# A change to a kernel

A Trainium2 kernel in Tile for eight cores. Each change is traced through the code before it is run; then its result is given, and at the end why.

## The inputs

From the reference program:

~~~python
D_MODEL = 1024
BATCH = 1
SEQ = 1024
DEPTH = 1
N_META = 16
EPS = 1e-6
MLA_HEADS = 8
Q_LORA_RANK = 384
KV_LORA_RANK = 256
QK_NOPE_DIM = 128
QK_ROPE_DIM = 64
V_HEAD_DIM = 128
MLA_WIDTH = MLA_HEADS * V_HEAD_DIM
ROPE_THETA = 10000.0
Q_BLOCK = 128
HGRN_KEY_DIM = 128
HGRN_HEADS = D_MODEL // HGRN_KEY_DIM
HGRN_VAL_DIM = D_MODEL // HGRN_HEADS
HGRN_K_WIDTH = HGRN_HEADS * HGRN_KEY_DIM
HGRN_V_WIDTH = HGRN_HEADS * HGRN_VAL_DIM
CHUNK = 64
SUB_CHUNK = 16
N_SUB = CHUNK // SUB_CHUNK
HGRN_PAD = CHUNK - N_META
D_FF = -(-8 * D_MODEL // (3 * 256)) * 256
IN_SIZES = [Q_LORA_RANK, KV_LORA_RANK, QK_ROPE_DIM,
            HGRN_K_WIDTH, HGRN_K_WIDTH, HGRN_K_WIDTH, HGRN_V_WIDTH, HGRN_V_WIDTH,
            D_MODEL, D_MODEL]
IN_WIDTH = int(sum(IN_SIZES))
IN_SPLIT = [int(v) for v in np.cumsum(IN_SIZES)[:-1]]
kernel_name = "hybrid_mla_hgrn2_gated_encoder"
_drawn_inputs = setup_float32
def setup_float32(seed: int = 0) -> dict:
    key = jax.random.key(0)
    ks = jax.random.split(key, 20)
    f32 = jnp.float32
    nrm = lambda k, shape, fan_in: jax.random.normal(k, shape, f32) * fan_in ** -0.5
    gain = lambda k, shape: 1.0 + 0.02 * jax.random.normal(k, shape, f32)
    return {
        "x": jax.random.normal(ks[0], (BATCH, SEQ, D_MODEL), f32),
        "meta_tokens": jax.random.normal(ks[1], (N_META, D_MODEL), f32),
        "g_mix_pre": gain(ks[2], (DEPTH, D_MODEL)),
        "w_in": nrm(ks[3], (DEPTH, D_MODEL, IN_WIDTH), D_MODEL),
        "g_cq": gain(ks[4], (DEPTH, Q_LORA_RANK)),
        "g_ckv": gain(ks[5], (DEPTH, KV_LORA_RANK)),
        "w_uq": nrm(ks[6], (DEPTH, Q_LORA_RANK, MLA_HEADS * (QK_NOPE_DIM + QK_ROPE_DIM)), Q_LORA_RANK),
        "w_ukv": nrm(ks[7], (DEPTH, KV_LORA_RANK, MLA_HEADS * (QK_NOPE_DIM + V_HEAD_DIM)), KV_LORA_RANK),
        "lb_logits": 0.1 * jax.random.normal(ks[8], (DEPTH + 1, 2, HGRN_K_WIDTH), f32),
        "g_hgrn": gain(ks[9], (DEPTH, HGRN_VAL_DIM)),
        "w_o": nrm(ks[10], (DEPTH, D_MODEL, D_MODEL), D_MODEL),
        "g_mix_post": gain(ks[11], (DEPTH, D_MODEL)),
        "g_ffn_pre": gain(ks[12], (DEPTH, D_MODEL)),
        "w_gate": nrm(ks[13], (DEPTH, D_MODEL, D_FF), D_MODEL),
        "w_up": nrm(ks[14], (DEPTH, D_MODEL, D_FF), D_MODEL),
        "w_down": nrm(ks[15], (DEPTH, D_FF, D_MODEL), D_FF),
        "g_ffn_post": gain(ks[16], (DEPTH, D_MODEL)),
    }
def setup_float32(seed=0):
    import zlib
    import numpy as np
    out = dict(_drawn_inputs(seed))
    spreads = {}
    factors = {'meta_tokens': 2.798,
     'g_cq': 8.0,
     'g_ckv': 8.0,
     'lb_logits': 22.475,
     'g_hgrn': 25.128,
     'g_mix_post': 3.428,
     'g_ffn_pre': 3.474,
     'g_ffn_post': 17.473}
    for name, (base, spread) in spreads.items():
        noise = np.random.default_rng([zlib.crc32(name.encode()), seed]).standard_normal(out[name].shape)
        drawn = base * np.exp(spread * noise) if base else spread * noise
        out[name] = __import__('jax').numpy.asarray(drawn.astype(out[name].dtype))
    for name, factor in factors.items():
        out[name] = (out[name] * factor).astype(out[name].dtype)
    return out
def setup_inputs():
    return {k: jnp.asarray(v).astype(jnp.bfloat16) for k, v in setup_float32(0).items()}
~~~

## The kernel

This version passes the check below. Parts that the changes do not touch are left out, as marked.

~~~python
import numpy as np
import concourse.bass as bass
from concourse import mybir
from concourse.kernels.custom_comms.mesh import (
    tile_mesh_allgather_device,
    tile_mesh_alltoall_device,
)
from concourse.libnrt import (
    PhysicalAddress,
    get_dma_mask_from_physical,
    logical_to_physical_core_id,
)
BF = mybir.dt.bfloat16
F32 = mybir.dt.float32
U8 = mybir.dt.uint8
HF = mybir.dt.float16
AF = mybir.ActivationFunctionType
OP = mybir.AluOpType
AX = mybir.AxisListType
GROUPS = [list(range(8))]
L, T, M = 1040, 1024, 16
D = 1024
DFF = 2816
EPS = 1e-6
NJ = 8
SCALE = 192.0 ** -0.5
ALL = ("core_a", "core_b", "hbm")
def input_shard_spec():
    return {"w_uq": (None, None, ALL), "w_ukv": (None, None, ALL), "lb_logits": (None, None, ALL)}
def _tables():
    inv = 10000.0 ** (-np.arange(0, 64, 2, dtype=np.float32) / 64)
    ang = np.arange(L, dtype=np.float32)[:, None] * inv[None, :].astype(np.float32)
    cos, sin = np.cos(ang).T, np.sin(ang).T
    return np.concatenate([cos, cos, -sin, sin], axis=0).astype(np.float32)
def _bytes(shape, dt):
    n = int(np.prod(shape[1:])) * {BF: 2, HF: 2, F32: 4, U8: 1}[dt]
    return (n + 31) // 32 * 32
class Region:
    def __init__(self, pool, base, limit, name):
        self.pool, self.off, self.end, self.name = pool, base, base + limit, name
    def __call__(self, name, shape, dt):
        n = _bytes(shape, dt)
        assert self.off + n <= self.end, (self.name, name, self.off + n - self.end)
        t = self.pool.tile(list(shape), dt, name=name, tag=name, offset=self.off)
        self.off += n
        return t
def kernel(tc, ins, outs):
    nc = tc.nc
    V, S, G, PE, SY = nc.vector, nc.scalar, nc.gpsimd, nc.tensor, nc.sync
# ... lines 50 to 62 left out
    same = (sidx // 32) == (tidx // 32)
    mf = np.tile((same & (sidx <= tidx)).astype(np.uint8), (1, 4))
    mb = np.tile((same & (sidx >= tidx)).astype(np.uint8), (1, 4))
    mask_d = nc.inline_tensor(np.concatenate([mf, mb], axis=1), name="mask_tab")
    with tc.sbuf_pool(name="ar", bufs=1) as pool, tc.psum_pool(name="ps", bufs=1) as psp:
        E0, E_N = 0, 63488
# ... lines 69 to 71 left out
        RE = Region(pool, E0, E_N, "E")
        RH = Region(pool, H0, H_N, "H")
        RR = Region(pool, R0, R_N, "R")
        RC = Region(pool, C0, 212800 - C0, "C")
        turn = {"big": 0, "sml": 0}
        def bank(name, shape, dt, b):
            return psp.tile(list(shape), dt, name=name, tag=name, offset=2048 * b)
        def big(name):
            turn["big"] += 1
            return bank(name, [128, 1024], F32, 2 * (turn["big"] % 3))
        def sml(name, shape, dt):
            turn["sml"] += 1
            return bank(name, shape, dt, 6 + turn["sml"] % 2)
        xt = [None] * NJ
        def load_x(eng, j, n):
            t = RE("x%d" % j, [128, n, 1024], BF)
            eng.dma_start(t[:], x[j * 128:(j + n) * 128, :].rearrange("(b p) d -> p b d", p=128))
            for i in range(n):
                xt[j + i] = t[:, i, :]
        ident = RC("ident", [128, 128], BF)
# ... lines 92 to 108 left out
        def load_head(s):
            SY.dma_start(wh[:, :, s * 128:(s + 1) * 128], w7[:, :, s, bass.ds(pid * 128, 128)])
# ... lines 111 to 135 left out
        wo = RC("wo", [128, 8, 1024], BF)
        SY.dma_start(wo[:], ins["w_o"][0].rearrange("(k p) c -> p k c", p=128))
        hown = RC("hown", [128, 1024], BF)
        SY.dma_start(hown[:], x[bass.ds(pid * 128, 128), :])
        gpost = RC("gpost", [128, 1024], BF)
        SY.dma_start(gpost[:], ins["g_mix_post"][0].partition_broadcast(128))
        gpost2 = RC("gpost2", [128, 1024], BF)
# ... lines 143 to 145 left out
        def load_wg(k):
            wg[k] = pool.tile([128, DFF], BF, name="wg%d" % k, tag="wg%d" % k, offset=E0 + 2 * DFF * k)
            SY.dma_start(wg[k][:], wgs[:, k, :])
# ... lines 149 to 157 left out
        mhalf = RC("mhalf", [128, 8], F32)
# ... lines 159 to 162 left out
        def after(b, a):
            tc.add_manual_dep(b.ins, a.ins.name, nosync, reason="order")
            return b
        def rstd(o, i, eps):
            p, n = o.shape[0], o.shape[1]
            V.tensor_scalar(o, i, eps, None, OP.add)
            G.tensor_tensor(o, o, mhalf[0:p, 0:n], OP.pow)
        junk = RH("junk", [128, 1024], BF)
        junkv = pool.tile([128, 1024], BF, name="junkv", tag="junkv", offset=RH.off + 8256)
# ... lines 172 to 177 left out
        tiles = [(xt[j], 128, M + 128 * j) for j in range(8)] + [(meta_x[:], 16, 0)]
        tps = {}
        def nsq(idx, eng):
            src = tiles[idx][0]
            if eng is S:
                S.activation(junk[:], src, AF.Square, accum_out=ssx[:, idx:idx + 1])
            else:
                V.scalar_tensor_tensor(junkv[:], src, 1.0, src, OP.mult, OP.mult, accum_out=ssx[:, idx:idx + 1])
            G.tensor_scalar(rsx[:, idx:idx + 1], ssx[:, idx:idx + 1], D * EPS, None, OP.add)
            rs_last[0] = G.tensor_tensor(rsx[:, idx:idx + 1], rsx[:, idx:idx + 1], mhalf[:, 0:1], OP.pow)
        rs_last = [None]
        def ntr(idx):
            src, np_, col = tiles[idx]
            dg = dg_[idx % 3]
            V.tensor_scalar(dg[:, 0:np_], identh[:, 0:np_], rsx[:, idx:idx + 1], 32.0, OP.mult, OP.mult)
            tp = big("tp%d" % idx)[:].rearrange("p (k t) -> p k t", k=8)
            for k in range(8):
                PE.matmul(tp[:, k, 0:np_], src[:, k * 128:(k + 1) * 128], dg[:, 0:np_], start=True, stop=True)
            tps[idx] = tp
        def nev(idx, ks=7):
            src, np_, col = tiles[idx]
            tp = tps[idx]
            V.tensor_tensor(hnT[:, 0:ks, col:col + np_], tp[:, 0:ks, 0:np_], gmb[:, 0:ks, :].broadcast_to([128, ks, np_]), OP.mult)
            for k in range(ks, 8):
                S.activation(hnT[:, k, col:col + np_], tp[:, k, 0:np_], AF.Copy, scale=gmix[:, k:k + 1])
# ... lines 203 to 205 left out
        def lb_ops():
            V.tensor_tensor(lbd[:, 0:2], gmix[:, 8:10], gmix[:, 10:12], OP.subtract)
            V.tensor_tensor(lbd[:, 2:4], gmix[:, 10:12], gmix[:, 8:10], OP.subtract)
            S.activation(lb[:], lbd[:], AF.Sigmoid)
            V.tensor_scalar(noml[:], lb[:, 2:4], -1.0, None, OP.mult)
        def proj_m():
            pm = sml("pm", [128, 16], F32)
            for k in range(8):
                PE.matmul(pm[:], wh[:, k, 128:256], hnT[:, k, 0:M], start=(k == 0), stop=(k == 7))
            return lambda: S.activation(sg[0][:, 0:M], pm[:], AF.Sigmoid)
# ... lines 216 to 218 left out
        bm = RH("bm", [128, 16], F32)
        et_ = [RH("et%d" % i, [128, T], BF) for i in range(3)]
        def late(nm):
            o, shp = {"kq1": (wc_off, [128, T]), "th": (wc_off + 2048, [128, 8, 384]), "g1": (wc_off + 8192, [128, 8, 128])}[nm]
            return pool.tile(shp, BF, name="l_" + nm, tag="l_" + nm, offset=E0 + o)
        kk_ = [RR("k0", [128, L], BF), RR("k1", [128, T], BF)]
        qT = RR("qT", [128, T], BF)
        def proj_f(d, h):
            ps = sml("pf%d%d" % (d, h), [128, 512], F32)
            for k in range(8):
                PE.matmul(ps[:], wh[:, k, (1 + d) * 128:(2 + d) * 128], hnT[:, k, M + h * 512:M + (h + 1) * 512],
                          start=(k == 0), stop=(k == 7))
            o = (M if d == 0 else 0) + h * 512
            return lambda: S.activation(sg[d][:, o:o + 512], ps[:], AF.Sigmoid)
        ET = mybir.EngineType
        with tc.manual_schedule(engines={ET.PE, ET.Activation, ET.DVE, ET.Pool}):
            nsq(0, S)
            nsq(1, V)
# ... lines 237 to 275 left out
        for d in range(2):
            V.tensor_scalar(kk_[d][:], sg[d][:], noml[:, d:d + 1], lb[:, 2 + d:3 + d], OP.mult, OP.add)
        for d in range(2):
            ln_last = after(S.activation(sg[d][:], sg[d][:], AF.Ln, scale=lb[:, 2 + d:3 + d], bias=lb[:, d:d + 1]), sig_last)
# ... lines 280 to 282 left out
        after(G.tensor_copy(wuq[:, :, 224:256], wuq[:, :, 128:160]), pow_last)
        g2_ps = sml("g2_ps", [128, 14], BF)
        PE.transpose(g2_ps[:, 0:13], vec2[:, :], ident[0:13, 0:13])
        gc = RC("gc", [128, 5], F32)
        V.tensor_scalar(gc[:, 0:3], g2_ps[:, 0:3], float(384.0 ** 0.5), None, OP.mult)
        V.tensor_scalar(gc[:, 3:5], g2_ps[:, 3:5], 16.0, None, OP.mult)
        gffT = RC("gffT", [128, 8], F32)
        V.tensor_copy(gffT[:], g2_ps[:, 5:13])
        hT = RR("hT", [128, 8, 144], HF)
        V.tensor_copy(hT[:, :, 0:128], hnT[:, :, bass.ds(pid * 128 + M, 128)])
        V.tensor_copy(hT[:, :, 128:144], hnT[:, :, 0:M])
        pc = big("pc")
        pcs = [pc[:, 0:144], pc[:, 144:288], pc[:, 288:432], pc[:, 512:656], pc[:, 656:800], pc[:, 800:944]]
        for c in range(6):
            for k in range(8):
                PE.matmul(pcs[c], wc[:, k, c * 128:(c + 1) * 128], hT[:, k, :], start=(k == 0), stop=(k == 7))
        sqc = RR("sqc", [128, 5, 144], BF)
        S.activation(sqc[:, 0:3, :], pc[:, 0:432].rearrange("p (c t) -> p c t", c=3), AF.Square)
        S.activation(sqc[:, 3:5, :], pc[:, 512:800].rearrange("p (c t) -> p c t", c=2), AF.Square)
        ssc = sml("ssc", [128, 2, 144], F32)
        for c in range(3):
            PE.matmul(ssc[:, 0, :], ones[:], sqc[:, c, :], start=(c == 0), stop=(c == 2))
# ... lines 305 to 308 left out
        epc = RC("epc", [128, 2], F32)
        G.memset(epc[:, 0:1], 384 * EPS)
        G.memset(epc[:, 1:2], 256 * EPS)
        for i in range(2):
            ln_last = S.activation(lnc[:, i, :], ssc[:, i, :], AF.Ln, bias=epc[:, i:i + 1])
# ... lines 314 to 319 left out
        for c in range(5):
            r = rsc[:, 0 if c < 3 else 1, :]
            V.scalar_tensor_tensor(mine[:, c, :], pcs[c][:, 0:128], gc[:, c:c + 1], r[:, 0:128], OP.mult, OP.mult)
            if c >= 3:
                V.scalar_tensor_tensor(cmz[:, c - 3, 0:16], pcs[c][:, 128:144], gc[:, c:c + 1], r[:, 128:144], OP.mult, OP.mult)
        rkp = RR("rkp", [128, 144], HF)
        V.tensor_tensor(rkp[:], pcs[5], rk[:], OP.mult)
        pkr = sml("pkr", [128, 144], F32)
        PE.matmul(pkr[:], foldT[:], rkp[:], start=True, stop=True)
        V.tensor_copy(mine[:, 5, :], pkr[:, 0:128])
        V.tensor_copy(krT[:, 0:16], pkr[:, 128:144])
        every = RR("every", [128, 8, 768], HF)
        tile_mesh_allgather_device(tc, every[:], mine[:].rearrange("p c t -> p (c t)"), "R p f -> S p R f", replica_groups=GROUPS)
        pq = big("pq")
        sq_ = late("kq1")
        for h in range(2):
            sl = slice(h * 512, (h + 1) * 512)
            for k in range(8):
                PE.matmul(pq[:, sl], wh[:, k, 0:128], hnT[:, k, M + h * 512:M + (h + 1) * 512], start=(k == 0), stop=(k == 7))
            after(S.activation(sq_[:, sl], pq[:, sl], AF.Tanh, scale=0.5), exp0)
            V.scalar_tensor_tensor(qT[:, sl], sq_[:, sl], 1.0, pq[:, sl], OP.add, OP.mult)
        vT = RR("vT", [128, 8, 128], BF)
        vm = RC("vm", [128, 128], BF)
        th = late("th")
        Gt = RC("Gt", [128, 8, 128], BF)
        tga = RC("tga", [128, 8, 128], BF)
        pvm = sml("pvm", [128, 128], F32)
        for k in range(8):
            PE.matmul(pvm[:], hnT[:, k, 0:128], wh[:, k, 384:512], start=(k == 0), stop=(k == 7))
        V.tensor_copy(vm[:], pvm[:])
        g1 = late("g1")
        def gates(jp):
            ps = big("pg%d" % jp)
            for jj in range(2):
                j = 2 * jp + jj
                p5 = ps[:, jj * 512:(jj + 1) * 512]
                for k in range(8):
                    PE.matmul(p5, hnT[:, k, M + 128 * j:M + 128 * (j + 1)], wh[:, k, 384:896],
                              start=(k == 0), stop=(k == 7))
            p3 = ps[:].rearrange("p (j c) -> p j c", j=2)
            sl = slice(2 * jp, 2 * jp + 2)
            S.activation(vT[:, sl, :], p3[:, :, 0:128], AF.Copy)
            after(S.activation(th[:, sl, :], p3[:, :, 128:512], AF.Tanh, scale=0.5), exp0)
            V.scalar_tensor_tensor(g1[:, sl, :], th[:, sl, 0:128], 1.0, p3[:, :, 128:256], OP.add, OP.mult)
        rst1 = rst[:, :]
        V.tensor_tensor_scan(b_[0][:], rst1, sg[0][:, M:L], 0.0, OP.mult, OP.add)
        V.tensor_tensor_scan(b_[1][:, ::-1], rst1, sg[1][:, ::-1], 0.0, OP.mult, OP.add)
        V.tensor_tensor_scan(bm[:], ones[:, 0:16], sg[0][:, 0:M], 0.0, OP.mult, OP.add)
        dm = RH("dm", [128, 16], F32)
        V.tensor_scalar(dm[:], bm[:], -1.0, bm[:, 15:16], OP.mult, OP.add)
        em = RH("em", [128, 16], BF)
        after(S.activation(em[:], dm[:], AF.Exp), exp0)
        ksm = RC("ksm", [128, 128], BF)
        G.memset(ksm[:], 0.0)
        V.tensor_tensor(ksm[:, 0:M], em[:], kk_[0][:, 0:M], OP.mult)
        dt_ = [pool.tile([128, T], F32, name="dt%d" % i, tag="dt%d" % i, offset=sg_off[i]) for i in range(2)]
        cnt = [0, 0]
        def dtmp():
            cnt[0] += 1
            return dt_[cnt[0] % 2]
        def etmp():
            cnt[1] += 1
            return et_[cnt[1] % 3]
        def v4(t):
            return t[:].rearrange("p (n b c) -> p n b c", b=4, c=32)
        def v3(t):
            return t[:].rearrange("p (m c) -> p m c", c=32)
        Asb, kstT, qI, Sbf = [], [], [], []
        Abuf = [RH("A%d" % d, [128, 8, 128], BF) for d in range(2)]
        ktbuf = [RH("kstT%d" % d, [128, 8, 128], BF) for d in range(2)]
        qibuf = [RH("qI%d" % d, [128, T], BF) for d in range(2)]
        shoff = {}
        def SH(nm, d):
            if nm not in shoff:
                shoff[nm] = RH.off
                RH.off += 2048
                assert RH.off <= RH.end
            return pool.tile([128, T], BF, name="%s%d" % (nm, d), tag="%s%d" % (nm, d), offset=shoff[nm])
        dec = []
        def hgrn_dir(d):
            b, k, q = b_[d], kk_[d], qT
            ko = M if d == 0 else 0
            kv = k[:, ko:ko + T]
            mid = 15 if d == 0 else 16
            end = 31 if d == 0 else 0
            order = [0, 1, 2, 3] if d == 0 else [3, 2, 1, 0]
            dr = dtmp()
            V.tensor_tensor(v3(dr), v3(b), v3(b)[:, :, mid:mid + 1].broadcast_to([128, 32, 32]), OP.subtract)
# ... lines 408 to 415 left out
            if d == 0:
                V.tensor_tensor(v4(dp)[:, :, 1:4, :], v4(b)[:, :, 1:4, :], v4(b)[:, :, 0:3, 31:32].broadcast_to([128, 8, 3, 32]), OP.subtract)
                V.tensor_copy(v4(dp)[:, :, 0, :], v4(b)[:, :, 0, :])
            else:
                V.tensor_tensor(v4(dp)[:, :, 0:3, :], v4(b)[:, :, 0:3, :], v4(b)[:, :, 1:4, 0:1].broadcast_to([128, 8, 3, 32]), OP.subtract)
                V.tensor_copy(v4(dp)[:, :, 3, :], v4(b)[:, :, 3, :])
            eP = etmp()
            after(S.activation(eP[:], dp[:], AF.Exp), exp0)
            Db = RH("Db%d" % d, [128, 8, 4], F32)
            after(S.activation(Db[:], v4(dp)[:, :, :, end], AF.Exp), exp0)
            qP = SH("qP", d)
# ... lines 427 to 433 left out
            r0, r1, r2, r3 = order
            Nm = RH("Nm%d" % d, [128, 8, 4], F32)
            Mm = RH("Mm%d" % d, [128, 8, 4], F32)
            Km = RH("Km%d" % d, [128, 8, 4], F32)
            G.memset(Nm[:], 1.0)
            G.memset(Mm[:], 1.0)
# ... lines 440 to 442 left out
            G.tensor_tensor(Nm[:, :, r3], Nm[:, :, r2], Db[:, :, r2], OP.mult)
            dc = RH("dec%d" % d, [128, 8], F32)
            G.tensor_tensor(dc[:], Nm[:, :, r3], Db[:, :, r3], OP.mult)
            dec.append(dc)
            G.tensor_copy(Mm[:, :, r2], Db[:, :, r3])
            G.tensor_tensor(Mm[:, :, r1], Db[:, :, r3], Db[:, :, r2], OP.mult)
# ... lines 449 to 451 left out
            def mulb(eng, o, i, m):
                eng.tensor_tensor(v4(o), v4(i), m[:, :, :].unsqueeze(3).broadcast_to([128, 8, 4, 32]), OP.mult)
# ... lines 454 to 457 left out
            mulb(V, kst, ks, Mm)
            lo = slice(0, 2) if d == 0 else slice(2, 4)
            hi = slice(2, 4) if d == 0 else slice(0, 2)
            kq = SH("kq", d)
            V.tensor_tensor(v4(kq)[:, :, lo, :], v4(ks)[:, :, lo, :], Km[:, :, lo].unsqueeze(3).broadcast_to([128, 8, 2, 32]), OP.mult)
            V.tensor_tensor(v4(kq)[:, :, hi, :], v4(qP)[:, :, hi, :], Km[:, :, hi].unsqueeze(3).broadcast_to([128, 8, 2, 32]), OP.mult)
            A = Abuf[d]
            G.memset(A[:], 0.0)
            for half in range(2):
                pl1 = sml("pl1_%d%d" % (d, half), [128, 4, 128], F32)
                pl2 = sml("pl2_%d%d" % (d, half), [128, 4, 64], F32)
                for n4 in range(4):
                    n = half * 4 + n4
                    c = slice(n * 128, (n + 1) * 128)
                    PE.matmul(pl1[:, n4, :], ks[:, c], qP[:, c], start=True, stop=True)
                for n4 in range(4):
                    n = half * 4 + n4
                    c = slice(n * 128, (n + 1) * 128)
                    hc = slice(n * 128 + 64, n * 128 + 128) if d == 0 else slice(n * 128, n * 128 + 64)
                    PE.matmul(pl2[:, n4, :], kq[:, c], kq[:, hc], start=True, stop=True)
                hs = slice(half * 4, half * 4 + 4)
                if d == 0:
                    S.copy(A[0:64, hs, 64:128], pl2[0:64, :, :])
                    S.copy(A[0:32, hs, 32:64], pl1[0:32, :, 32:64])
                    S.copy(A[64:96, hs, 96:128], pl1[64:96, :, 96:128])
                else:
                    S.copy(A[64:128, hs, 0:64], pl2[64:128, :, :])
                    S.copy(A[32:64, hs, 0:32], pl1[32:64, :, 0:32])
                    S.copy(A[96:128, hs, 64:96], pl1[96:128, :, 64:96])
                pd = sml("pd%d%d" % (d, half), [128, 4, 128], F32)
                for n4 in range(4):
                    n = half * 4 + n4
                    c = slice(n * 128, (n + 1) * 128)
                    PE.matmul(pd[:, n4, :], kd[:, c], qd[:, c], start=True, stop=True)
                V.copy_predicated(A[:, hs, :], masks[:, d * 512:(d + 1) * 512].rearrange("p (n c) -> p n c", n=4), pd[:])
            Asb.append(A)
            kt = ktbuf[d]
            tp = sml("ktp%d" % d, [128, 8, 128], BF)
            for n in range(8):
                PE.transpose(tp[:, n, :], kst[:, n * 128:(n + 1) * 128], ident[:])
            S.copy(kt[:], tp[:])
            kstT.append(kt)
        gates(0)
        hgrn_dir(0)
        gates(1)
        gates(2)
        hgrn_dir(1)
        gates(3)
        qn = RR("qn", [128, T], HF)
        qr = RR("qr", [128, T], HF)
        rqp = RR("rqp", [128, T], HF)
        knT = RR("knT", [128, L], HF)
        pq2 = big("pq2")
        for h in range(2):
            for k in range(3):
                mv = every[:, 4 * h:4 * h + 4, k * 128:(k + 1) * 128]
                PE.matmul(pq2[:, h * 512:(h + 1) * 512], wuq[:, k, 128:256], mv, start=(k == 0), stop=(k == 2))
        V.tensor_tensor(rqp[:], pq2[:], rq[:], OP.mult)
        pk = big("pk")
        for h in range(2):
            for k in range(2):
                mv = every[:, 4 * h:4 * h + 4, 384 + k * 128:384 + (k + 1) * 128]
                PE.matmul(pk[:, h * 512:(h + 1) * 512], wukv[:, k, 0:128], mv, start=(k == 0), stop=(k == 1))
        S.copy(knT[:, M:L], pk[:])
        pq1 = big("pq1")
        for h in range(2):
            for k in range(3):
                mv = every[:, 4 * h:4 * h + 4, k * 128:(k + 1) * 128]
                PE.matmul(pq1[:, h * 512:(h + 1) * 512], wuq[:, k, 0:128], mv, start=(k == 0), stop=(k == 2))
        S.copy(qn[:], pq1[:])
        pqr = big("pqr")
        for h in range(2):
            PE.matmul(pqr[:, h * 512:(h + 1) * 512], foldT[:], rqp[:, h * 512:(h + 1) * 512], start=True, stop=True)
        S.copy(qr[:, :], pqr[:])
        vv = RC("vv", [128, 9, 130], BF)
        G.memset(vv[:, :, 128:130], 1.0)
        G.memset(vv[:, 8, 128:130], 0.0)
        G.memset(vv[0:M, 8, 128:130], 1.0)
        pmeta = big("pmeta")
        pkm = pmeta[:, 0:16]
        for k in range(2):
            PE.matmul(pkm, wukv[:, k, 0:128], cmz[:, k, 0:16], start=(k == 0), stop=(k == 1))
        V.tensor_copy(knT[:, 0:M], pkm)
        pv2 = pmeta[:, 512:640]
        for k in range(2):
            PE.matmul(pv2, cmz[:, k, :], wukv[:, k, 128:256], start=(k == 0), stop=(k == 1))
        V.tensor_copy(vv[:, 8, 0:128], pv2)
        V.tensor_copy(krT[:, M:L].rearrange("p (r t) -> p r t", r=8), every[:, :, 640:768])
        pv = big("pv")
        for n in range(8):
            for k in range(2):
                PE.matmul(pv[:, n * 128:(n + 1) * 128], every[:, n, 384 + k * 128:384 + (k + 1) * 128], wukv[:, k, 128:256],
                          start=(k == 0), stop=(k == 1))
        S.copy(vv[:, 0:8, 0:128], pv[:].rearrange("p (n c) -> p n c", n=8))
        mx = RC("mx", [128, 8], F32)
        nb = RC("nb", [128, 8], F32)
        rsm = RC("rsm", [128, 8], F32)
        St = [RC("St%d" % d, [128, 128], F32) for d in range(2)]
        Sbf = [RC("Sb%d" % d, [128, 8, 128], BF) for d in range(2)]
        tpm = bank("tpm", [128, 128], BF, 6)
        PE.transpose(tpm[:], ksm[:], ident[:])
        kmT = RH("kmT", [128, 128], BF)
        V.tensor_copy(kmT[:], tpm[:])
        pu = [bank("pu%d" % d, [128, 8, 128], F32, 4 + 2 * d) for d in range(2)]
        PE.matmul(pu[0][:, 7, :], kmT[:], vm[:], start=True, stop=True)
        for n in range(7):
            PE.matmul(pu[0][:, n, :], kstT[0][:, n, :], vT[:, n, :], start=True, stop=True)
        for n in range(7, 0, -1):
            PE.matmul(pu[1][:, n, :], kstT[1][:, n, :], vT[:, n, :], start=True, stop=True)
        def states():
            V.tensor_copy(St[0][:], pu[0][:, 7, :])
            V.tensor_copy(St[1][:], pu[1][:, 7, :])
            for i in range(7):
                G.tensor_copy(Sbf[0][:, i, :], St[0][:])
                V.scalar_tensor_tensor(St[0][:], St[0][:], dec[0][:, i:i + 1], pu[0][:, i, :], OP.mult, OP.add)
                G.tensor_copy(Sbf[1][:, 6 - i, :], St[1][:])
                if i < 6:
                    V.scalar_tensor_tensor(St[1][:], St[1][:], dec[1][:, 6 - i:7 - i], pu[1][:, 6 - i, :], OP.mult, OP.add)
            G.tensor_copy(Sbf[0][:, 7, :], St[0][:])
        states()
        psm = big("psm")[:, 0:128].rearrange("p (j m) -> p j m", j=8)
        for j in range(8):
            c = slice(j * 128, (j + 1) * 128)
            PE.matmul(psm[:, j, :], qn[:, c], knT[:, 0:M], start=True, stop=False)
            PE.matmul(psm[:, j, :], qr[:, c], krT[:, 0:M], start=False, stop=True)
        sm_ = RC("sm_", [128, 8, 16], F32)
        V.tensor_copy(sm_[:], psm)
        mxm = RC("mxm", [128, 8], F32)
        V.tensor_reduce(mxm[:], sm_[:], AX.X, OP.max)
        ghs = RC("ghs", [128, 128], BF)
        V.tensor_scalar(ghs[:], ghg[:], 0.25 * float(128.0 ** 0.5), None, OP.mult)
        V.scalar_tensor_tensor(g1[:], th[:, :, 256:384], 1.0, g1[:], OP.add, OP.mult)
        V.tensor_tensor(Gt[:], g1[:], ghs[:].unsqueeze(1).broadcast_to([128, 8, 128]), OP.mult)
        V.tensor_scalar(tga[:], th[:, :, 128:256], 0.5, 0.5, OP.mult, OP.add)
        G.tensor_scalar(gpost[:], gpost[:], 32.0, None, OP.mult)
        G.tensor_scalar(gpost2[:], gpost2[:], 32.0, None, OP.mult)
        AT = Region(pool, E0 + 45056, E_N - 45056, "AT")
        Pb = [AT("P%d" % i, [128, 9 * 128], BF) for i in range(3)]
# ... lines 596 to 601 left out
        osq = RC("osq", [128, 8, 128], BF)
        rr = RC("rr", [128, 8, 128], BF)
        sso = RC("sso", [128, 8], F32)
        rso = RC("rso", [128, 8], F32)
        mixT = RC("mixT", [128, 8, 128], BF)
        sps, tqs, poms, PTs, mas = {}, {}, {}, {}, {}
        def scores(j):
            c = slice(j * 128, (j + 1) * 128)
            ps = bank("s_%d" % j, [128, 1024], F32, 2 * (j % 2))
            for h in range(2):
                kc = slice(M + h * 512, M + (h + 1) * 512)
                PE.matmul(ps[:, h * 512:(h + 1) * 512], qn[:, c], knT[:, kc], start=True, stop=False)
                PE.matmul(ps[:, h * 512:(h + 1) * 512], qr[:, c], krT[:, kc], start=False, stop=True)
            V.tensor_reduce(mx[:, j:j + 1], ps[:], AX.X, OP.max)
            V.tensor_scalar(nb[:, j:j + 1], mx[:, j:j + 1], mxm[:, j:j + 1], -SCALE, OP.max, OP.mult)
            sps[j] = ps
        def exps(j):
            P = Pb[j % 3]
            S.activation(P[:, 0:T], sps[j][:], AF.Exp, scale=SCALE, bias=nb[:, j:j + 1])
            S.activation(P[:, T:L], sm_[:, j, :], AF.Exp, scale=SCALE, bias=nb[:, j:j + 1])
        def transp(j):
            P = Pb[j % 3]
            tq = bank("tq%d" % j, [128, 8, 128], BF, 4 + j % 2)
            pom = bank("pom%d" % j, [128, 512], F32, 6 + j % 2)
            mt = pom[:, 256:320].bitcast(BF)
            for n in range(9):
                PE.transpose(tq[:, n, :] if n < 8 else mt, P[:, n * 128:(n + 1) * 128], ident[:])
            tqs[j], poms[j] = (tq, mt), pom
        def evac(j):
            tq, mt = tqs[j]
            PT = pool.tile([128, 9, 128], BF, name="PT%d" % j, tag="PT%d" % j, offset=Tb[j % 3])
            S.copy(PT[:, 0:5, :], tq[:, 0:5, :])
            V.tensor_copy(PT[:, 5:8, :], tq[:, 5:8, :])
            V.tensor_copy(PT[:, 8, :], mt)
            PTs[j] = PT
        def pvmul(j):
            po = poms[j][:, 0:130]
            for n in range(9):
                PE.matmul(po, PTs[j][:, n, :], vv[:, n, :], start=(n == 0), stop=(n == 8))
            V.reciprocal(rsm[:, j:j + 1], po[:, 128:129])
            ma = pool.tile([128, 128], BF, name="ma%d" % j, tag="ma%d" % j, offset=mab + 256 * j)
            V.scalar_tensor_tensor(ma[:], po[:, 0:128], rsm[:, j:j + 1], tga[:, j, :], OP.mult, OP.mult)
            (V if j == 7 else G).tensor_tensor(ma[:], ma[:], rr[:, j, :], OP.add)
            mas[j] = ma
        def hgrn_out(g):
            po_ = bank("po_%d" % g, [128, 4, 128], F32, 6 + g)
            for m in range(4):
                n = 4 * g + m
                c = slice(n * 128, (n + 1) * 128)
                o = po_[:, m, :]
                PE.matmul(o, Asb[0][:, n, :], vT[:, n, :], start=True, stop=False)
                PE.matmul(o, Asb[1][:, n, :], vT[:, n, :], start=False, stop=False)
                if n < 7:
                    PE.matmul(o, qI[1][:, c], Sbf[1][:, n, :], start=False, stop=False)
                PE.matmul(o, qI[0][:, c], Sbf[0][:, n, :], start=False, stop=True)
            S.copy(osb[:, 4 * g:4 * g + 4, :], po_[:])
        def hgrn_norm():
            G.tensor_tensor(osq[:], osb[:], osb[:], OP.mult)
            V.tensor_reduce(sso[:], osq[:], AX.X, OP.add)
            G.tensor_scalar(rso[:], sso[:], 4 * 128 * EPS, None, OP.add)
            G.tensor_tensor(rso[:], rso[:], mhalf[:], OP.pow)
            G.tensor_tensor(rr[:], osb[:], Gt[:], OP.mult)
            G.tensor_tensor(rr[:], rr[:], rso[:].unsqueeze(2).broadcast_to([128, 8, 128]), OP.mult)
        with tc.manual_schedule(engines={ET.PE, ET.Activation, ET.DVE, ET.Pool}):
            scores(0)
            exps(0)
            scores(1)
            exps(1)
            for g in range(2):
                hgrn_out(g)
            for j in range(8):
                if j < 6:
                    scores(j + 2)
                transp(j)
                evac(j)
                if j < 6:
                    exps(j + 2)
                if j == 0:
                    hgrn_norm()
                else:
                    pvmul(j - 1)
            ptm = bank("ptm", [128, 8, 128], BF, 0)
            for j in range(7):
                PE.transpose(ptm[:, j, :], mas[j][:], ident[:])
            S.copy(mixT[:, 0:7, :], ptm[:, 0:7, :])
            pvmul(7)
            pt7 = bank("pt7", [128, 128], BF, 2)
            PE.transpose(pt7[:], mas[7][:], ident[:])
            V.tensor_copy(mixT[:, 7, :], pt7[:])
        mixR = RC("mixR", [128, 8, 128], BF)
        tile_mesh_alltoall_device(tc, mixR[:], mixT[:], replica_groups=GROUPS)
        wu = pool.tile([128, 8, DFF], BF, name="wu", tag="wu", offset=H0)
        wd = pool.tile([128, 22, 1024], BF, name="wd", tag="wd", offset=R0)
        wus = ins["w_up"][0].rearrange("(k p) c -> p k c", p=128)
        wds = ins["w_down"][0].rearrange("(k p) c -> p k c", p=128)
        fch = [(i * 512, min(512, DFF - i * 512)) for i in range(6)]
        for k in range(3, 8):
            load_wg(k)
        for k in range(0, 8, 2):
            SY.dma_start(wu[:, k:k + 2, :], wus[:, k:k + 2, :])
        G.tensor_copy(wd[:, 0:22, 0:1], mixR[:, 0, 0:22].unsqueeze(2))
        for k in range(0, 22, 4):
            e = min(22, k + 4)
            SY.dma_start(wd[:, k:e, :], wds[:, k:e, :])
        H2 = Region(pool, E0 + 45056, E_N - 45056, "H2")
        def j2(i):
            return pool.tile([128, 1024], BF, name="j2_%d" % i, tag="j2_%d" % i, offset=h2t_end)
        h2t_end = H2.off + 4096 + 2048 + 2048
        py = big("py")
        st = RC("st", [128, 12], F32)
        t1 = H2("t1", [128, 1024], F32)
        h2b = H2("h2b", [128, 1024], BF)
        h2T = H2("h2T", [128, 8, 128], BF)
        def norm_stats(ps, o, jk):
            S.activation(jk[:, 0:512], ps[:, 0:512], AF.Square, accum_out=st[:, o + 1:o + 2])
            G.tensor_scalar(st[:, o + 2:o + 3], st[:, o + 1:o + 2], D * EPS, None, OP.add)
            S.activation(jk[:, 512:1024], ps[:, 512:1024], AF.Square, accum_out=st[:, o + 3:o + 4])
            V.tensor_tensor(st[:, o:o + 1], st[:, o + 3:o + 4], st[:, o + 2:o + 3], OP.add)
            G.tensor_tensor(st[:, o:o + 1], st[:, o:o + 1], mhalf[:, 0:1], OP.pow)
        for h in range(2):
            for k in range(8):
                PE.matmul(py[:, h * 512:(h + 1) * 512], mixR[:, k, :], wo[:, k, h * 512:(h + 1) * 512], start=(k == 0), stop=(k == 7))
        norm_stats(py, 0, j2(0))
        pt = sml("pt", [128, 8, 128], BF)
        for h in range(2):
            c = slice(h * 512, (h + 1) * 512)
            V.scalar_tensor_tensor(t1[:, c], py[:, c], st[:, 0:1], gpost[:, c], OP.mult, OP.mult)
            V.tensor_tensor(h2b[:, c], t1[:, c], hown[:, c], OP.add)
            for k in range(4 * h, 4 * h + 4):
                PE.transpose(pt[:, k, :], h2b[:, k * 128:(k + 1) * 128], ident[:])
        for h in range(2):
            k = slice(4 * h, 4 * h + 4)
            V.tensor_tensor(h2T[:, k, :], pt[:, k, :], gffT[:, k].unsqueeze(2).broadcast_to([128, 4, 128]), OP.mult)
        S.activation(j2(1)[:], h2b[:], AF.Square, accum_out=st[:, 5:6])
        rstd(st[:, 4:5], st[:, 5:6], D * EPS)
        V.tensor_scalar(st[:, 4:5], st[:, 4:5], 32.0, None, OP.mult)
        G.tensor_tensor(t1[:], t1[:], hown[:], OP.add)
        h2 = t1
        ffT = H2("ffT", [128, 22, 128], BF)
        ffs = {}
        def ff_T(i):
            fn = fch[i][1]
            nt = fn // 128
            ptf = sml("ptf%d" % i, [128, 4, 128], BF)
            for u in range(nt):
                PE.transpose(ptf[:, u, :], ffs[i][:, u * 128:(u + 1) * 128], ident[:])
            V.tensor_copy(ffT[:, 4 * i:4 * i + nt, :], ptf[:, 0:nt, :])
        for i, (f0, fn) in enumerate(fch):
            pgu = big("pgu%d" % i)
            for k in range(8):
                PE.matmul(pgu[:, 0:fn], h2T[:, k, :], wg[k][:, f0:f0 + fn], start=(k == 0), stop=(k == 7))
            for k in range(8):
                PE.matmul(pgu[:, 512:512 + fn], h2T[:, k, :], wu[:, k, f0:f0 + fn], start=(k == 0), stop=(k == 7))
            sl = pool.tile([128, 512], BF, name="sil%d" % i, tag="sil%d" % i, offset=H2.off + 2048 * (i % 2))
            S.activation(sl[:, 0:fn], pgu[:, 0:fn], AF.Silu, scale=st[:, 4:5])
            ff = pool.tile([128, 512], BF, name="ff%d" % i, tag="ff%d" % i, offset=H2.off + 2048 * (i % 2) + 1024)
            V.scalar_tensor_tensor(ff[:, 0:fn], pgu[:, 512:512 + fn], st[:, 4:5], sl[:, 0:fn], OP.mult, OP.mult)
            ffs[i] = ff
            if i:
                ff_T(i - 1)
        acc = big("acc")
        for h in range(2):
            for f in range(22):
                if h == 0 and f == 12:
                    ff_T(5)
                PE.matmul(acc[:, h * 512:(h + 1) * 512], ffT[:, f, :], wd[:, f, h * 512:(h + 1) * 512],
                          start=(f == 0), stop=(f == 21))
        norm_stats(acc, 8, j2(2))
        NP = 4
        W = 1024 // NP
        t2 = pool.tile([128, 1024], F32, name="t2", tag="t2", offset=E0 + 2048)
        ob = [pool.tile([128, W], BF, name="ob%d" % h, tag="ob%d" % h, offset=E0 + 2 * W * h) for h in range(NP)]
        oall = [pool.tile([128, 8, W], BF, name="oall%d" % h, tag="oall%d" % h, offset=wo_off + 16 * W * h) for h in range(NP)]
        for h in range(NP):
            c = slice(h * W, (h + 1) * W)
            V.scalar_tensor_tensor(t2[:, c], acc[:, c], st[:, 8:9], gpost2[:, c], OP.mult, OP.mult)
            V.tensor_tensor(ob[h][:], t2[:, c], h2[:, c], OP.add)
        print("SBUF left", {r.name: r.end - r.off for r in (RE, RH, RR, RC, H2)})
        with tc.collective(replica_groups=GROUPS, shared_outs=[o[:] for o in oall], sems=NP) as cc:
            for arm in tc.SwitchCoreId([mybir.EngineType.Pool], n=128):
                r = arm.logical % 8
                base = arm.logical - r
                phys = [logical_to_physical_core_id(base + q, arm.node_id_4) for q in range(8)]
                masks_ = [get_dma_mask_from_physical(phys[q], phys[0]) for q in range(8)]
                if r == 0:
                    cc.wait_entry_barrier(synchronizes=[o[:] for o in oall])
                    for h in range(NP):
                        cc.wait_inc(cc.sems[h], sum(m.bit_count() for m in masks_[1:]), acquire=[oall[h][:]])
                else:
                    pa = PhysicalAddress.from_phys(phys[0], node_id=arm.node_id_4)
                    for h in range(NP):
                        cc.remote_dma(oall[h][:, r, :], ob[h][:], remote_sem=cc.sems[h], pid=pa.pnc,
                                      routing_id=pa.rid, dma_engine_mask=masks_[r])
        with tc.If(pid == 0):
            o4 = out[0].rearrange("(r p) (h f) -> p r h f", p=128, h=NP)
            for h in range(NP):
                S.dma_start(o4[:, 0, h, :], ob[h][:])
                SY.dma_start(o4[:, 1:8, h, :], oall[h][:, 1:8, :])
~~~

## The check

Each version is built for the chip and then run in the instruction-level simulator with its race detector on. The run must end, and the outputs must be finite and agree with the reference within bounds. A version can fail by a data race, a semaphore race, a deadlock, NaN or inf, wrong values, a read of memory that it has not written, or a refusal by the build. The simulator fills memory that was never written with NaN and refuses most reads of bytes that still belong to an earlier tile. Tile gives a tile its slot at its first write; tiles of one tag take their slots in the order in which the code first writes them, while other ready work may be reordered; a deadlock over slots is found when the kernel is built.

## Change 1, to the kernel above

~~~diff
--- before.py
+++ after.py
@@ -503,6 +503,21 @@
         gates(2)
         hgrn_dir(1)
         gates(3)
+        St = [RC("St%d" % d, [128, 128], F32) for d in range(2)]
+        Sbf = [RC("Sb%d" % d, [128, 8, 128], BF) for d in range(2)]
+        tpm = sml("tpm", [128, 128], BF)
+        PE.transpose(tpm[:], ksm[:], ident[:])
+        kmT = RH("kmT", [128, 128], BF)
+        V.tensor_copy(kmT[:], tpm[:])
+        pu0 = big("pu0")[:].rearrange("p (n c) -> p n c", n=8)
+        PE.matmul(pu0[:, 7, :], kmT[:], vm[:], start=True, stop=True)
+        for n in range(7):
+            PE.matmul(pu0[:, n, :], kstT[0][:, n, :], vT[:, n, :], start=True, stop=True)
+        V.tensor_copy(St[0][:], pu0[:, 7, :])
+        G.tensor_copy(Sbf[0][:, 0, :], St[0][:])
+        for i in range(7):
+            V.scalar_tensor_tensor(St[(i + 1) % 2][:], St[i % 2][:], dec[0][:, i:i + 1], pu0[:, i, :], OP.mult, OP.add)
+            G.tensor_copy(Sbf[0][:, i + 1, :], St[(i + 1) % 2][:])
         qn = RR("qn", [128, T], HF)
         qr = RR("qr", [128, T], HF)
         rqp = RR("rqp", [128, T], HF)
@@ -552,29 +567,15 @@
         mx = RC("mx", [128, 8], F32)
         nb = RC("nb", [128, 8], F32)
         rsm = RC("rsm", [128, 8], F32)
-        St = [RC("St%d" % d, [128, 128], F32) for d in range(2)]
-        Sbf = [RC("Sb%d" % d, [128, 8, 128], BF) for d in range(2)]
-        tpm = bank("tpm", [128, 128], BF, 6)
-        PE.transpose(tpm[:], ksm[:], ident[:])
-        kmT = RH("kmT", [128, 128], BF)
-        V.tensor_copy(kmT[:], tpm[:])
-        pu = [bank("pu%d" % d, [128, 8, 128], F32, 4 + 2 * d) for d in range(2)]
-        PE.matmul(pu[0][:, 7, :], kmT[:], vm[:], start=True, stop=True)
-        for n in range(7):
-            PE.matmul(pu[0][:, n, :], kstT[0][:, n, :], vT[:, n, :], start=True, stop=True)
+        pu1 = bank("pu1", [128, 8, 128], F32, 6)
         for n in range(7, 0, -1):
-            PE.matmul(pu[1][:, n, :], kstT[1][:, n, :], vT[:, n, :], start=True, stop=True)
-        def states():
-            V.tensor_copy(St[0][:], pu[0][:, 7, :])
-            V.tensor_copy(St[1][:], pu[1][:, 7, :])
-            for i in range(7):
-                G.tensor_copy(Sbf[0][:, i, :], St[0][:])
-                V.scalar_tensor_tensor(St[0][:], St[0][:], dec[0][:, i:i + 1], pu[0][:, i, :], OP.mult, OP.add)
-                G.tensor_copy(Sbf[1][:, 6 - i, :], St[1][:])
-                if i < 6:
-                    V.scalar_tensor_tensor(St[1][:], St[1][:], dec[1][:, 6 - i:7 - i], pu[1][:, 6 - i, :], OP.mult, OP.add)
-            G.tensor_copy(Sbf[0][:, 7, :], St[0][:])
-        states()
+            PE.matmul(pu1[:, n, :], kstT[1][:, n, :], vT[:, n, :], start=True, stop=True)
+        def bwd_states():
+            V.tensor_copy(St[0][:], pu1[:, 7, :])
+            G.tensor_copy(Sbf[1][:, 6, :], St[0][:])
+            for i in range(1, 7):
+                V.scalar_tensor_tensor(St[i % 2][:], St[(i + 1) % 2][:], dec[1][:, 7 - i:8 - i], pu1[:, 7 - i, :], OP.mult, OP.add)
+                G.tensor_copy(Sbf[1][:, 6 - i, :], St[i % 2][:])
         psm = big("psm")[:, 0:128].rearrange("p (j m) -> p j m", j=8)
         for j in range(8):
             c = slice(j * 128, (j + 1) * 128)
@@ -641,7 +642,7 @@
             V.reciprocal(rsm[:, j:j + 1], po[:, 128:129])
             ma = pool.tile([128, 128], BF, name="ma%d" % j, tag="ma%d" % j, offset=mab + 256 * j)
             V.scalar_tensor_tensor(ma[:], po[:, 0:128], rsm[:, j:j + 1], tga[:, j, :], OP.mult, OP.mult)
-            (V if j == 7 else G).tensor_tensor(ma[:], ma[:], rr[:, j, :], OP.add)
+            (V if j >= 6 else G).tensor_tensor(ma[:], ma[:], rr[:, j, :], OP.add)
             mas[j] = ma
         def hgrn_out(g):
             po_ = bank("po_%d" % g, [128, 4, 128], F32, 6 + g)
@@ -665,6 +666,7 @@
         with tc.manual_schedule(engines={ET.PE, ET.Activation, ET.DVE, ET.Pool}):
             scores(0)
             exps(0)
+            bwd_states()
             scores(1)
             exps(1)
             for g in range(2):
@@ -676,18 +678,25 @@
                 evac(j)
                 if j < 6:
                     exps(j + 2)
-                if j == 0:
+                if j == 1:
                     hgrn_norm()
-                else:
+                if j:
                     pvmul(j - 1)
             ptm = bank("ptm", [128, 8, 128], BF, 0)
-            for j in range(7):
+            dum = bank("dum", [128, 512], F32, 1)
+            def warm_up(n, rhs):
+                for _ in range(n):
+                    PE.matmul(dum[:], ident[:], rhs, start=True, stop=True)
+            for j in range(6):
                 PE.transpose(ptm[:, j, :], mas[j][:], ident[:])
+            pvmul(7)
+            warm_up(3, wo[:, 0, 0:512])
+            PE.transpose(ptm[:, 6, :], mas[6][:], ident[:])
             S.copy(mixT[:, 0:7, :], ptm[:, 0:7, :])
-            pvmul(7)
             pt7 = bank("pt7", [128, 128], BF, 2)
             PE.transpose(pt7[:], mas[7][:], ident[:])
             V.tensor_copy(mixT[:, 7, :], pt7[:])
+            warm_up(6, wo[:, 0, 0:512])
         mixR = RC("mixR", [128, 8, 128], BF)
         tile_mesh_alltoall_device(tc, mixR[:], mixT[:], replica_groups=GROUPS)
         wu = pool.tile([128, 8, DFF], BF, name="wu", tag="wu", offset=H0)
@@ -712,30 +721,42 @@
         t1 = H2("t1", [128, 1024], F32)
         h2b = H2("h2b", [128, 1024], BF)
         h2T = H2("h2T", [128, 8, 128], BF)
-        def norm_stats(ps, o, jk):
-            S.activation(jk[:, 0:512], ps[:, 0:512], AF.Square, accum_out=st[:, o + 1:o + 2])
-            G.tensor_scalar(st[:, o + 2:o + 3], st[:, o + 1:o + 2], D * EPS, None, OP.add)
-            S.activation(jk[:, 512:1024], ps[:, 512:1024], AF.Square, accum_out=st[:, o + 3:o + 4])
-            V.tensor_tensor(st[:, o:o + 1], st[:, o + 3:o + 4], st[:, o + 2:o + 3], OP.add)
-            G.tensor_tensor(st[:, o:o + 1], st[:, o:o + 1], mhalf[:, 0:1], OP.pow)
+        def stats(ps, o, jk, h):
+            c = slice(h * 512, (h + 1) * 512)
+            S.activation(jk[:, c], ps[:, c], AF.Square, accum_out=st[:, o + 1 + h:o + 2 + h])
+            if h == 0:
+                G.tensor_scalar(st[:, o + 1:o + 2], st[:, o + 1:o + 2], D * EPS, None, OP.add)
+            else:
+                G.tensor_tensor(st[:, o:o + 1], st[:, o + 1:o + 2], st[:, o + 2:o + 3], OP.add)
+                G.tensor_tensor(st[:, o:o + 1], st[:, o:o + 1], mhalf[:, 0:1], OP.pow)
+        jk0 = j2(0)
+        HC = [slice(0, 512), slice(512, 1024)]
+        pt = bank("pt", [128, 8, 128], BF, 6)
+        dum2 = bank("dum2", [128, 512], F32, 7)
+        def warm_up2(n):
+            for _ in range(n):
+                PE.matmul(dum2[:], ident[:], wo[:, 0, 0:512], start=True, stop=True)
+        man = tc.manual_schedule(engines={ET.PE, ET.Activation, ET.DVE, ET.Pool})
+        man.__enter__()
         for h in range(2):
             for k in range(8):
-                PE.matmul(py[:, h * 512:(h + 1) * 512], mixR[:, k, :], wo[:, k, h * 512:(h + 1) * 512], start=(k == 0), stop=(k == 7))
-        norm_stats(py, 0, j2(0))
-        pt = sml("pt", [128, 8, 128], BF)
+                PE.matmul(py[:, HC[h]], mixR[:, k, :], wo[:, k, HC[h]], start=(k == 0), stop=(k == 7))
+            stats(py, 0, jk0, h)
+            V.tensor_tensor(t1[:, HC[h]], py[:, HC[h]], gpost[:, HC[h]], OP.mult)
+        warm_up2(9)
         for h in range(2):
-            c = slice(h * 512, (h + 1) * 512)
-            V.scalar_tensor_tensor(t1[:, c], py[:, c], st[:, 0:1], gpost[:, c], OP.mult, OP.mult)
-            V.tensor_tensor(h2b[:, c], t1[:, c], hown[:, c], OP.add)
+            V.scalar_tensor_tensor(h2b[:, HC[h]], t1[:, HC[h]], st[:, 0:1], hown[:, HC[h]], OP.mult, OP.add)
             for k in range(4 * h, 4 * h + 4):
                 PE.transpose(pt[:, k, :], h2b[:, k * 128:(k + 1) * 128], ident[:])
+            warm_up2(2)
+        S.activation(j2(1)[:], h2b[:], AF.Square, accum_out=st[:, 5:6])
         for h in range(2):
             k = slice(4 * h, 4 * h + 4)
             V.tensor_tensor(h2T[:, k, :], pt[:, k, :], gffT[:, k].unsqueeze(2).broadcast_to([128, 4, 128]), OP.mult)
-        S.activation(j2(1)[:], h2b[:], AF.Square, accum_out=st[:, 5:6])
-        rstd(st[:, 4:5], st[:, 5:6], D * EPS)
-        V.tensor_scalar(st[:, 4:5], st[:, 4:5], 32.0, None, OP.mult)
-        G.tensor_tensor(t1[:], t1[:], hown[:], OP.add)
+        G.tensor_scalar(st[:, 4:5], st[:, 5:6], D * EPS, None, OP.add)
+        G.tensor_tensor(st[:, 4:5], st[:, 4:5], mhalf[:, 0:1], OP.pow)
+        G.tensor_scalar(st[:, 4:5], st[:, 4:5], 32.0, None, OP.mult)
+        V.scalar_tensor_tensor(t1[:], t1[:], st[:, 0:1], hown[:], OP.mult, OP.add)
         h2 = t1
         ffT = H2("ffT", [128, 22, 128], BF)
         ffs = {}
@@ -760,22 +781,23 @@
             if i:
                 ff_T(i - 1)
         acc = big("acc")
+        jk2 = pool.tile([128, 1024], BF, name="jk2", tag="jk2", offset=E0 + 6144)
+        t2 = pool.tile([128, 1024], F32, name="t2", tag="t2", offset=E0 + 2048)
         for h in range(2):
             for f in range(22):
                 if h == 0 and f == 12:
                     ff_T(5)
-                PE.matmul(acc[:, h * 512:(h + 1) * 512], ffT[:, f, :], wd[:, f, h * 512:(h + 1) * 512],
-                          start=(f == 0), stop=(f == 21))
-        norm_stats(acc, 8, j2(2))
+                PE.matmul(acc[:, HC[h]], ffT[:, f, :], wd[:, f, HC[h]], start=(f == 0), stop=(f == 21))
+            stats(acc, 8, jk2, h)
+            V.tensor_tensor(t2[:, HC[h]], acc[:, HC[h]], gpost2[:, HC[h]], OP.mult)
         NP = 4
         W = 1024 // NP
-        t2 = pool.tile([128, 1024], F32, name="t2", tag="t2", offset=E0 + 2048)
-        ob = [pool.tile([128, W], BF, name="ob%d" % h, tag="ob%d" % h, offset=E0 + 2 * W * h) for h in range(NP)]
+        ob = [pool.tile([128, W], BF, name="ob%d" % h, tag="ob%d" % h, offset=E0 + 8192 + 2 * W * h) for h in range(NP)]
         oall = [pool.tile([128, 8, W], BF, name="oall%d" % h, tag="oall%d" % h, offset=wo_off + 16 * W * h) for h in range(NP)]
         for h in range(NP):
             c = slice(h * W, (h + 1) * W)
-            V.scalar_tensor_tensor(t2[:, c], acc[:, c], st[:, 8:9], gpost2[:, c], OP.mult, OP.mult)
-            V.tensor_tensor(ob[h][:], t2[:, c], h2[:, c], OP.add)
+            V.scalar_tensor_tensor(ob[h][:], t2[:, c], st[:, 8:9], h2[:, c], OP.mult, OP.add)
+        man.__exit__(None, None, None)
         print("SBUF left", {r.name: r.end - r.off for r in (RE, RH, RR, RC, H2)})
         with tc.collective(replica_groups=GROUPS, shared_outs=[o[:] for o in oall], sems=NP) as cc:
             for arm in tc.SwitchCoreId([mybir.EngineType.Pool], n=128):
~~~

### Trace

1. Hunks in order.
 - After `gates(3)`: `St`, `Sbf`, `tpm`, `kmT` move up; `tpm` becomes `sml`; `pu0` is a `big` tile; the forward chain alternates `St[0]`/`St[1]`.
 - The old block shrinks to `pu1` (bank 6, 4096 B, so banks 6 and 7) and `bwd_states`.
 - `pvmul`: the last add goes to V for j = 6 and 7.
 - `bwd_states()` is called after `exps(0)`; `hgrn_norm()` moves to j = 1.
 - `dum` (bank 1) with warm-up matmuls; `pvmul(7)` comes before the transpose of `mas[6]`.
 - `stats` replaces `norm_stats`; `pt` in bank 6, `dum2` in bank 7; a manual schedule by `man.__enter__()`; `t1` is formed without the rstd factor first.
 - Tail: `jk2` at E0+6144, `t2` at E0+2048, `ob` at E0+8192; per-half statistics.

2. Forward chain values. The old code copied the state into `Sbf[0][i]` before update i. The new code writes `Sbf[0][0]` from `pu0[:, 7]`. Then i=0 computes St1 = St0·dec0[0]+pu0[0] into slot 1; i=3 computes St0 = St1·dec0[3]+pu0[3] into slot 4; i=6 computes St1 = St0·dec0[6]+pu0[6] into slot 7. All eight slots match.

3. Backward chain. Slot 6 is `pu1[:, 7]`. i=1 uses dec1[6], pu1[6], slot 5, as the old i=0 update did. i=6 uses dec1[1], pu1[1], slot 0. Slot 7 of `Sbf[1]` is never written; is it read? `if n < 7:` guards that matmul, so it is not.

4. Does reusing `St` by both directions race? The forward chain ends with G reading `St[1]`, and bwd writes `St[0]`, then `St[1]`. These are accesses of the same tiles, so Tile records the WAR edges between G and V. The forward work precedes the manual block in the code, so no edge points backward.

5. Are the inputs of the moved block ready? `kstT[0]`, `dec[0]` come from `hgrn_dir(0)`, `vT` 0..7 from the four `gates`, `ksm` and `vm` earlier. `kstT[1]` is used only in `pu1`. Parts of `hgrn_dir` are omitted, but `dec.append` and `kstT.append` are printed. `St`, `Sbf` and `kmT` keep their regions and sizes, so the totals do not grow.

6. Is `pu0` sound in PSUM? 8×128 fp32 gives slices 0..3 in one bank and 4..7 in the next. Every matmul is a single start/stop group. The Trainium skill's PSUM page says `first_mm` clears bits, not data, so slice 7 survives slices 4..6. In the forward chain V takes only `pu0` from PSUM and `St`, `dec` from SBUF; G takes only SBUF.

7. `pu1` occupies banks 6 and 7 until `bwd_states`. Does a later `sml` or `bank` user hold it up in a cycle? The next writer of bank 6 is `po_0` in `hgrn_out(0)`, after `bwd_states`. On V the order is reduce 0, nb 0, bwd, reduce 1; bwd waits for the `pu1` matmuls and `dec[1]`, already queued before the block, and for G's copies. PE runs scores(1) without needing bwd. No cycle.

8. `big` rotates once more. If the omitted lines call it nowhere, `psm` is call 23 (banks 4 and 5), `py` is 24 (0 and 1), `pgu0` 25 (2), `pgu2` 27 (0), `acc` 31 (2 and 3). `tq0` in bank 4 waits for `sm_`'s copy, which precedes the block. `pgu2` waits for `py`'s readers, which precede it. `acc` waits for `pgu3`'s readers, issued before `pgu4`. With any other phase each overlapped tile still has only earlier accessors.

9. `hgrn_norm` at j = 1 versus `pvmul(0)`: both fall at j = 1, norm first, so `rr` is written before `G` adds it. `osb` is filled by `hgrn_out` before the loop. The lines that place `osb` are omitted; its readers still precede the tail.

10. Tail of attention. PE: transposes 0..5, `pvmul(7)`, three dums, transpose 6, `pt7`. `S.copy(mixT[:, 0:7...` follows transpose 6, so slice 6 is written before its read. `dum` in bank 1 and `ptm` in bank 0 both lie under `s_6`, whose last reader `exps(6)` was issued at j = 4. `dum` has no reader, and its operands `ident` and `wo` are loaded bf16 tiles of legal shape.

11. `stats` columns: o=0 writes 1, 2, 0; o=8 writes 9, 10, 8; the middle norm uses 4, 5. `st` has 12 columns. The eps is added once, in column o+1, and the sum of both halves is raised to −0.5. `G` works in place on its own partitions, so the Pool cross-core warning does not apply.

12. `stats(py, 0, jk0, h)` and V's product read one bank on two engines. The Trainium skill's PSUM page says ACT and DVE reads of one bank and quadrant collide. Tile serialises any same-bank pair of two engines within a tensor. For `acc`, half 0 is read in its own bank while PE fills the other. Thus no collision.

13. Values of the mix output: t1 = py·gpost, h2b = t1·rstd+hown, then `t1` in place becomes t1·rstd+hown. That is the old h2. The in-place write follows both h2b reads on V. `st[:, 4:5]` still gets (sum+D·eps)^−0.5·32 before `Silu` uses it.

14. Manual order of the FFN, could it lock? `pt` bank 6 and `dum2` bank 7 have no accessors after h2T and the last warm-up, so `ptf` can follow. `ff_T(i-1)` follows `pgu`i on PE and waits for V's ff(i−1), already queued. Slot of `ff`2 needs `ff_T(0)`, issued at i=1. `ff_T(5)` at f=12 writes ffT 20 and 21 before f=20. V's copy for it precedes the `acc` products.

15. SBUF overlaps. H2: t1 to 4096, h2b to 6144, h2T to 8192, ffT from 8192. `j2` sits at 8192 as well; its last use, `j2(1)`, is the Square before any ffT write. For `acc`, half 0's statistics run while ffT is still read; is it overwritten? `jk2` is at E0+6144..8192, not there. `t2` is 2048..6144, `ob` 8192..10240: disjoint. All lie over `wg0` (0..5632) and `wg1` (5632..11264), last read in `pgu5`, earlier on PE. 

16. `oall` covers `wo` exactly (4×4096 B = 16384 B). The new reads of `wo` in `warm_up2` precede the collective. `man.__exit__` comes before that collective, so it stays outside the manual block.

17. Weighing: no step leads to a failure. The riskiest new access is scratch during `acc` half 0; `offset=E0 + 6144` closes it by staying off ffT. What remains open is a scheduling cycle or an unseen line in the omitted parts. The forecast is that the version passes.

Verdict before the run: it passes the check (chance of passing: 86 in 100).

### Result

The version passed the check.

## Why change 1 passed

A near version deadlocked:

~~~text
concourse.bass_interp.DeadlockException: Deadlock detected!
Tile j2_2_1622 (needed by I-1623, InstActivation from kernel.py::726) is waiting for a slot of tag 'j2_2' (without tag= or offset=, a tile's tag is its name) of pool 'ar' (bufs=1); live tiles on the bytes of that tag's free slots: ffT_1437.
If tiles on the same bytes must be live at the same time, give one of them other bytes, for example with offset= or a larger ring window.
Core 0, ins I-1624, InstTensorScalarPtr from kernel.py::728 deadlocked waiting for instruction I-1623, InstActivation from kernel.py::726 to complete in instruction I-1624
[cut]
~~~

From that version to this one:

~~~diff
--- before.py
+++ after.py
@@ -730,4 +730,5 @@
                 G.tensor_tensor(st[:, o:o + 1], st[:, o + 1:o + 2], st[:, o + 2:o + 3], OP.add)
                 G.tensor_tensor(st[:, o:o + 1], st[:, o:o + 1], mhalf[:, 0:1], OP.pow)
+        jk0 = j2(0)
         HC = [slice(0, 512), slice(512, 1024)]
         pt = bank("pt", [128, 8, 128], BF, 6)
@@ -741,5 +742,5 @@
             for k in range(8):
                 PE.matmul(py[:, HC[h]], mixR[:, k, :], wo[:, k, HC[h]], start=(k == 0), stop=(k == 7))
-            stats(py, 0, j2(0), h)
+            stats(py, 0, jk0, h)
             V.tensor_tensor(t1[:, HC[h]], py[:, HC[h]], gpost[:, HC[h]], OP.mult)
         warm_up2(9)
@@ -781,4 +782,5 @@
                 ff_T(i - 1)
         acc = big("acc")
+        jk2 = pool.tile([128, 1024], BF, name="jk2", tag="jk2", offset=E0 + 6144)
         t2 = pool.tile([128, 1024], F32, name="t2", tag="t2", offset=E0 + 2048)
         for h in range(2):
@@ -787,5 +789,5 @@
                     ff_T(5)
                 PE.matmul(acc[:, HC[h]], ffT[:, f, :], wd[:, f, HC[h]], start=(f == 0), stop=(f == 21))
-            stats(acc, 8, j2(2), h)
+            stats(acc, 8, jk2, h)
             V.tensor_tensor(t2[:, HC[h]], acc[:, HC[h]], gpost2[:, HC[h]], OP.mult)
         NP = 4
~~~

The place that could most easily break is the scratch tile that takes the discarded squares in the tail. The change runs `stats(acc, 8, jk2, h)` after each half, so the half 0 Square on the Activation engine is written before the second half's matmuls, which read `ffT[:, f, :]` for all 22 slices again.

The rule comes from the message: a tile needs a free slot on its bytes, and `ffT_1437` was live on those of tag `j2_2`. The code agrees: `j2` tiles start at `h2t_end`, 4096 + 2048 + 2048 = 8192 bytes into H2, exactly where `ffT` starts. In the near version the Square I-1623 needed `j2_2_1622`, and the add I-1624 waited for I-1623. Likely, under the manual schedule's code order, the slot request came before the later matmuls that would release `ffT`; the message does not name those.

`offset=E0 + 6144` gives `jk2` bytes 6144 to 8192 from E0. They lie in `wg1` (5632 to 11264), last read by the gate matmuls of `pgu5`, written before `acc`. `t2` (2048 to 6144) and `ob` (8192 to 10240) are disjoint from them.

In the earlier kernel `norm_stats(acc, 8, j2(2))` stood after both halves, so every reader of `ffT` came before it.

On a chip. No chip run of this version is shown, and a pass in the simulator leaves that open.

The trace in hindsight. The forecast was right. Step 15 decided it: it placed `j2` and `ffT` both at 8192, asked whether half 0's statistics overwrite an `ffT` still being read, and closed that with `jk2` at E0+6144 to 8192. The near run shows the same overlap as a slot deadlock.

Step 8's bank numbers assume that the left-out lines call `big` only nine times through `ntr`; step 9 rests on the unseen place of `osb`, and step 16 on the unseen `wo_off`. The pass settles, for build and simulator, the scheduling cycle that step 17 left open.

To carry over. When a statistic is moved forward into the loop that produces its input, under a manual schedule, check that its scratch tile's bytes belong to no tile that later trips of that loop still read.
